# A change to a kernel

A Trainium2 kernel in Tile. Each change is traced through the code before it is run; then its result is given, and at the end why.

## The inputs

From the reference program:

~~~python
D_MODEL = 1024
BATCH = 1
SEQ = 512
DEPTH = 1
PLE_DIM = 256
ATTN_HEADS = 8
ATTN_KV_HEADS = 2
ATTN_HEAD_DIM = 64
ATTN_GROUPS = ATTN_HEADS // ATTN_KV_HEADS
WINDOW = 128
ATTN_BLOCK = 128
ROPE_THETA = 10000.0
DN_HEADS = 4
DN_HEAD_DIM = 128
DN_CONV = 4
DN_CHUNK = 64
D_FF = 4 * D_MODEL
EPS = 1e-6
ATTN_Q = ATTN_HEADS * ATTN_HEAD_DIM
ATTN_KV = ATTN_KV_HEADS * ATTN_HEAD_DIM
DN_W = DN_HEADS * DN_HEAD_DIM
MIX_WIDTH = ATTN_Q + DN_W
SPLIT_SIZES = (ATTN_Q, ATTN_KV, ATTN_KV, DN_W, DN_W, DN_W, DN_W, DN_HEADS, DN_HEADS)
D_IN = sum(SPLIT_SIZES)
CONV_CH = 3 * DN_W
RET_HEADS = 4
RET_DK = 128
RET_DV = 256
RET_CHUNK = 128
DIFF_HEADS = 4
DIFF_DK = 128
DIFF_DV = 256
Q_BLOCK = 128
N_GROUPS = 4
EXPERTS_PER_GROUP = 8
N_EXPERTS = 32
TOP_K = 2
D_EXPERT = 512
MOE_BLOCK = 128
RET_QK = 512
RET_V = 1024
DIFF_QK = 1024
DIFF_V = 1024
IN_OFFSETS = (512, 1024, 2048, 3072, 4096, 5120, 6144, 7168)
D_IN_2 = 8192
_drawn_inputs = setup_inputs
def setup_inputs(seed=0):
    out = dict(first_inputs(seed))
    for name, value in second_inputs(seed + 1).items():
        if name != "x":
            out[name + "_2"] = value
    return out
def setup_inputs(seed=0):
    import zlib
    import numpy as np
    out = dict(_drawn_inputs(seed))
    spreads = {}
    factors = {'sinks': 4.029,
     'norm_ple': 12.241,
     'lam_k2_2': 2.759,
     'diff_norm_2': 3.633,
     'b_router_expert_2': 3.697,
     'norm_final_2': 8.466,
     'b_router_group_2': 3.398}
    for name, (base, spread) in spreads.items():
        noise = np.random.default_rng([zlib.crc32(name.encode()), seed]).standard_normal(out[name].shape)
        drawn = base * np.exp(spread * noise) if base else spread * noise
        out[name] = __import__('jax').numpy.asarray(drawn.astype(out[name].dtype))
    for name, factor in factors.items():
        out[name] = (out[name] * factor).astype(out[name].dtype)
    return out
~~~

## The kernel

This version passes the check below. Parts that the changes do not touch are left out, as marked.

~~~python
from contextlib import ExitStack
import numpy as np
import concourse.bass as bass
import concourse.tile as tile
from concourse import mybir
from concourse._compat import with_exitstack
F32 = mybir.dt.float32
F32R = mybir.dt.float32r
I32 = mybir.dt.int32
AF = mybir.ActivationFunctionType
ALU = mybir.AluOpType
AX = mybir.AxisListType
PSUM = bass.MemoryType.PSUM
P = 128
S = 512
NT = S // P
D = 1024
KT = D // P
EPS = 1e-6
NEG = -1e30
NE = 32
DE = 512
BASE = 64
NSLOT = 2 * BASE + 512
BIG = 4096.0
_VECS = [("g_mix", 8), ("g_mlp", 8), ("g_ple", 8), ("g_fin", 8), ("g_mix2", 8), ("g_ffn2", 8),
         ("dn_norm", 1), ("diff_norm", 2), ("c", 8), ("conv", 48), ("lam", 4), ("sinks", 8),
         ("a_log", 16), ("dt_bias", 16), ("b_ada", 48), ("b_rt", 36)]
_VOFF = {}
# ... lines 30 to 33 left out
NVEC = _n
_CONSTS0 = [("ident", 128)]
_CONSTS1 = [("madd", 128), ("lev", 7 * 128), ("utri", 128), ("sel_last", 128), ("mask_s", 256)]
_CONSTSR = [("cos1", 512), ("sin1", 512)]
# ... lines 38 to 40 left out
def _offsets(spec):
    off, n = {}, 0
    for k, w in spec:
        off[k] = (n, w)
        n += w
    return off, n
_GROUPS = {"c0": _CONSTS0, "c1": _CONSTS1, "cr": _CONSTSR, "c3": _CONSTS3, "c2": _CONSTS2}
_COFF = {g: _offsets(spec) for g, spec in _GROUPS.items()}
_CGRP = {k: g for g, spec in _GROUPS.items() for k, _ in spec}
# ... lines 50 to 82 left out
    slots = np.concatenate([np.arange(BASE), np.arange(BASE + 512)]).astype(f32)
# ... lines 84 to 92 left out
def _wt(w):
    k, n = w.shape
    return np.ascontiguousarray(w.reshape(k // P, P, n // P, P).transpose(1, 2, 0, 3)).reshape(P, -1)
def _col(v):
    return v.reshape(-1, P).T
def _bc(v):
    v = np.asarray(v).reshape(1, -1)
    return np.broadcast_to(v, (P, v.shape[1]))
def _pack(I):
    A = {}
    I = {k: np.asarray(v) for k, v in I.items()}
# ... lines 104 to 123 left out
    rq, rk, rv, rg, dq, dk, dv, gr, gd = np.split(w2, [512, 1024, 2048, 3072, 4096, 5120, 6144, 7168], axis=1)
    parts = []
# ... lines 126 to 159 left out
    v["a_log"] = _bc(np.tile(I["a_log"][0], 4))
    v["dt_bias"] = _bc(np.tile(I["dt_bias"][0], 4))
# ... lines 162 to 168 left out
class K:
    def __init__(self, ctx, tc, T, out, dbg=None):
        self.out = out
        self.ctx, self.tc, self.nc, self.T = ctx, tc, tc.nc, T
        self.dbg = dbg or (lambda name, ap: None)
        self.cp = ctx.enter_context(tc.tile_pool(name="cp", bufs=1))
        self.ps = ctx.enter_context(tc.tile_pool(name="ps", bufs=4, space=PSUM))
        self.right = ctx.enter_context(ExitStack())
        self.wp = self.right.enter_context(self.pool("wp", "right"))
        self.hp = self.right.enter_context(self.pool("hp", "right"))
    def pool(self, name, side=None):
        return self.tc.tile_pool(name=name, bufs=1, side=side, reuse_waits="tile")
    def acc(self, name="acc"):
        return self.ps.tile([P, 512], F32, name=name, tag="acc", bufs=3)
    def pt(self, name="pt"):
        return self.ps.tile([P, 512], F32, name=name, tag="pt", bufs=4)
    def v(self, name, i=0, n=1):
        o = _VOFF[name][0]
        return self.vecs[:, o + i:o + i + n]
    def c(self, name, a=0, b=None):
        g = _CGRP[name]
        o, w = _COFF[g][0][name]
        return self.ct[g][:, o + a:o + (w if b is None else b)]
    def load_consts(self, pool, g):
        self.ct[g] = pool.tile([P, _COFF[g][1]], F32, name="ct_" + g)
        self.nc.scalar.dma_start(self.ct[g], self.T[g])
    def split(self, hi, lo, src, scale=None):
        nc = self.nc
        if scale is None:
            nc.scalar.activation(hi, src, AF.Copy)
            nc.vector.tensor_sub(lo, src, hi.bitcast(F32))
        else:
            nc.scalar.activation(hi, src, AF.Identity, scale=scale)
            nc.vector.scalar_tensor_tensor(lo, src, scale, hi.bitcast(F32), op0=ALU.mult, op1=ALU.subtract)
    def wchunk(self, ap):
        nc = self.nc
        raw = self.wp.tile([P, 1024], F32, name="wraw", bufs=4)
        hi = self.wp.tile([P, 1024], F32R, name="whi", bufs=3)
        lo = self.wp.tile([P, 1024], F32R, name="wlo", bufs=3)
        nc.sync.dma_start(raw, ap)
        self.split(hi, lo, raw)
        return hi, lo
    def wtile(self, name, i):
        return self.wchunk(self.T[name][:, i * 1024:(i + 1) * 1024])
    def mm3(self, ps, w, uh, ul, off=0, start=True, stop=True):
        nc = self.nc
        hi, lo = w
        n = len(uh)
        for k in range(n):
            ws = slice(off + k * P, off + (k + 1) * P)
            nc.tensor.matmul(ps, hi[:, ws], uh[k], start=(start and k == 0), stop=False)
            nc.tensor.matmul(ps, hi[:, ws], ul[k], start=False, stop=False)
            nc.tensor.matmul(ps, lo[:, ws], uh[k], start=False, stop=(stop and k == n - 1))
    def rsqrt(self, pool, src, m, scale, name):
        nc = self.nc
        ms = pool.tile([P, m], F32, name=name + "_ms", tag="rs_ms", bufs=2)
        r = pool.tile([P, m], F32, name=name + "_r", tag="rs_r", bufs=2)
        t = pool.tile([P, m], F32, name=name + "_t", tag="rs_t", bufs=2)
        o = pool.tile([P, m], F32, name=name, tag=name, bufs=1)
        nc.vector.tensor_scalar(ms, src, float(scale), EPS, op0=ALU.mult, op1=ALU.add)
        nc.scalar.activation(r, ms, AF.Ln)
        nc.scalar.activation(r, r, AF.Exp, scale=-0.5)
# ... lines 231 to 234 left out
        return o
    def rowsum(self, ps, acc):
        for j in range(NT):
            self.nc.tensor.matmul(ps[:, j:j + 1], acc[:, j * P:(j + 1) * P], self.ones[:, :1], start=True, stop=True)
    def rowbc(self, ps, col, n=NT):
        for j in range(n):
            self.nc.tensor.matmul(ps[:, j * P:(j + 1) * P], col[:, j:j + 1].to_broadcast([P, P]),
                                  self.c("ident"), start=True, stop=True)
    def transposes(self, ps, srcs, ident=None):
        for j, s in enumerate(srcs):
            self.nc.tensor.transpose(ps[:, j * P:(j + 1) * P], s, ident if ident is not None else self.c("ident"))
    def consts_in(self):
        nc, T = self.nc, self.T
        self.vecs = self.cp.tile([P, NVEC], F32, name="vecs")
        nc.scalar.dma_start(self.vecs, T["vecs"])
        self.ct = {}
        self.load_consts(self.cp, "c0")
        self.ones = self.cp.tile([P, P], F32, name="ones")
        nc.gpsimd.memset(self.ones, 1.0)
    def u_tiles(self):
        t = [[self.hp.tile([P, S], F32R, name=f"u{i}", tag="u", bufs=16) for i in range(KT)] for _ in range(2)]
        return t
    def first(self):
        nc, tc, T = self.nc, self.tc, self.T
        self.hT = [self.hp.tile([P, S], F32, name=f"hT{k}") for k in range(KT)]
        for k in range(KT):
            nc.scalar.dma_start(self.hT[k], T["xT"][:, k * S:(k + 1) * S])
        self.mod = self.cp.tile([P, 48], F32, name="modT")
        self.w_rt = self.hp.tile([P, KT * 36], F32, name="w_rt")
# ... lines 264 to 272 left out
    def norm_begin(self, gname, ap):
        nc = self.nc
        tmp = lambda n: ap.tile([P, S], F32, name=n, tag="tmp", bufs=6)
        uh, ul = self.u_tiles()
        ss = ap.tile([P, S], F32, name="ss")
# ... lines 278 to 283 left out
        ps = self.pt("ps_ss")
# ... lines 285 to 288 left out
        rb = ap.tile([P, S], F32, name="rb")
        nc.scalar.activation(rb, pb, AF.Copy)
        return uh, ul, rb
    def mixer1(self):
        nc, tc, T = self.nc, self.tc, self.T
        with ExitStack() as es:
            ap = es.enter_context(self.pool("m1"))
            tmp = lambda n, w=S: ap.tile([P, w], F32, name=n, tag="tmp", bufs=6)
            big = lambda n: ap.tile([P, S], F32, name=n, tag="g", bufs=10)
# ... lines 298 to 300 left out
            qkv = {n: ap.tile([P, 4, S], F32, name=n) for n in ("kT", "qT")}
            vb = ap.tile([P, 4, NT, P], F32, name="vb")
            gb = ap.tile([P, NT, 8], F32, name="gb")
# ... lines 304 to 306 left out
            def tile_(n):
                ps = self.acc()
                self.mm3(ps, self.wtile("w_in", n), uh, ul)
                return ps
# ... lines 311 to 315 left out
                nc.tensor.transpose(pg[:, c * 8:(c + 1) * 8], t8[0:8, c * P:(c + 1) * P], self.c("ident")[0:8, 0:8])
            nc.vector.tensor_copy(gb, pg[:, :32].rearrange("p (c x) -> p c x", c=NT))
            G = self.gates(ap, gb)
            def conv(ps, ch, dst):
                xp = tmp("xp", S + 3)
                nc.gpsimd.memset(xp[:, 0:3], 0.0)
                nc.vector.tensor_mul(xp[:, 3:], ps, rb)
                y = tmp("cy")
                cw = lambda j: self.v("conv", ch * 4 + j)
                nc.scalar.activation(y, xp[:, 0:S], AF.Identity, scale=cw(0))
                for j in range(1, 4):
                    nc.vector.scalar_tensor_tensor(y, xp[:, j:j + S], cw(j), y, op0=ALU.mult, op1=ALU.add)
                nc.scalar.activation(dst, y, AF.Silu)
# ... lines 329 to 389 left out
    def gates(self, ap, gb):
        nc = self.nc
        t = lambda n: ap.tile([P, NT, 4], F32, name=n)
# ... lines 393 to 395 left out
        nc.scalar.activation(beta, b_, AF.Exp, scale=-1.0)
# ... lines 397 to 401 left out
        nc.scalar.activation(y, y, AF.Exp, scale=-1.0)
# ... lines 403 to 416 left out
        gc = ap.tile([P, 16], F32, name="gc")
# ... lines 418 to 420 left out
        dl = ap.tile([P, 16], F32, name="dlast")
        nc.scalar.activation(dl, pl[:, 0:16], AF.Exp)
        kd = ap.tile([P, 16], F32, name="kdec")
        nc.vector.tensor_sub(kd, pl[:, 0:16], gc)
        nc.scalar.activation(kd, kd, AF.Exp)
        eg = ap.tile([P, 16], F32, name="egc")
        nc.scalar.activation(eg, gc, AF.Exp)
        bf = beta.rearrange("p c h -> p (c h)")
        be = ap.tile([P, 16], F32, name="begc")
        nc.vector.tensor_mul(be, bf, eg)
        return dict(beta=bf, gc=gc, dl=dl, kd=kd, be=be)
    def delta(self, ap, kT, qT, vb, G, z, dh, dl, big, tmp):
        nc = self.nc
        H = 4
        r4 = lambda t: t.rearrange("p (h c) -> p h c", h=H)
        bch = lambda cols: cols.unsqueeze(2).to_broadcast([P, H, P])
        S_ = None
        oT = [big("oT") for _ in range(H)]
        ident4 = self.c("ident").unsqueeze(1).to_broadcast([P, H, P])
        for c in range(NT):
            sl = slice(c * P, (c + 1) * P)
            w = lambda n, b=1: ap.tile([P, H, P], F32, name=n, bufs=b)
            x = lambda n: ap.tile([P, H, P], F32, name=n, tag="dw", bufs=6)
# ... lines 444 to 472 left out
            nc.vector.tensor_mul(kb, r4(pk2), bch(col("be")))
            nc.vector.tensor_mul(kd, r4(pk2), bch(col("kd")))
            lv = lambda i: self.c("lev", i * P, (i + 1) * P).unsqueeze(1).to_broadcast([P, H, P])
            U = w("U", 2)
# ... lines 477 to 483 left out
            for i in range(1, 7):
# ... lines 485 to 489 left out
                A = x("A")
# ... lines 491 to 503 left out
                U = U2
# ... lines 505 to 530 left out
            if c < NT - 1:
# ... lines 532 to 541 left out
                S_ = S2
# ... lines 543 to 556 left out
    def sliding(self, ap, akT, aqT, avT, dh, dl):
# ... lines 558 to 561 left out
        v = ap.tile([P, NT, P], F32, name="av")
        nc.scalar.activation(v, pv.rearrange("p (c d) -> p c d", c=NT), AF.Copy)
        col = lambda n: ap.tile([P, 4], F32, name=n, bufs=2)
        for n in range(NT):
# ... lines 566 to 569 left out
            for g in range(2):
# ... lines 571 to 573 left out
                s = ap.tile([P, 4, 256], F32, name="as", bufs=2)
# ... lines 575 to 591 left out
                for kt in range(nk // P):
                    pp = self.pt("pap")
                    self.transposes(pp, [s[:, i, kt * P:(kt + 1) * P] for i in range(4)])
                    pT = ap.tile([P, 512], F32, name="apT", tag="tmp", bufs=6)
# ... lines 596 to 603 left out
    def mlp(self):
        nc, tc, T = self.nc, self.tc, self.T
        with ExitStack() as es:
            ap = es.enter_context(self.pool("mlp"))
            uh, ul, rb = self.norm_begin("g_mlp", ap)
            sc = ap.tile([P, KT], F32, name="silu_c")
            nc.scalar.activation(sc, self.v("c", 0, KT), AF.Silu)
            pm = self.ps.tile([P, 512], F32, name="pmod", tag="pmod", bufs=1)
            def ada(j):
                acc = ap.tile([P, D], F32, name="adac", bufs=2)
                for kk in range(KT // 2):
                    raw = ap.tile([P, 2 * D], F32, name="adaw", bufs=2)
# ... lines 616 to 629 left out
            for c in range(4):
                ah, al = [], []
                for i in range(KT):
# ... lines 633 to 635 left out
                    t = ap.tile([P, S], F32, name="relu", tag="tmp", bufs=6)
                    nc.vector.scalar_tensor_tensor(t, ps, 0.0, rb, op0=ALU.max, op1=ALU.mult)
                    nc.scalar.activation(t, t, AF.Square)
                    h = ap.tile([P, S], F32R, name="ah", tag="act", bufs=20)
                    l = ap.tile([P, S], F32R, name="al", tag="act", bufs=20)
# ... lines 641 to 653 left out
    def ple(self):
        nc, tc, T = self.nc, self.tc, self.T
        with ExitStack() as es:
            ap = es.enter_context(self.pool("ple"))
            p = ap.tile([P, 2 * S], F32, name="pT")
            nc.scalar.dma_start(p, T["pT"])
            p2 = [ap.tile([P, 2 * S], F32R, name=f"p_{i}") for i in range(2)]
# ... lines 661 to 663 left out
            tmp = lambda n: ap.tile([P, S], F32, name=n, tag="tmp", bufs=6)
            s1 = ap.tile([P, S], F32, name="s1")
            s2 = ap.tile([P, S], F32, name="s2")
# ... lines 667 to 688 left out
            m = ap.tile([P, NT], F32, name="m2")
# ... lines 690 to 694 left out
            for r in (r1, r2):
                pb = self.pt("ps_rb")
                self.rowbc(pb, r)
                t = ap.tile([P, S], F32, name="rb12", bufs=2)
                nc.scalar.activation(t, pb, AF.Copy)
                rbs.append(t)
            gm = ap.tile([P, KT], F32, name="gm")
# ... lines 702 to 719 left out
    def rope_tables(self):
        nc = self.nc
        self.load_consts(self.p2, "c3")
        self.cs = self.p2.tile([P, S], F32, name="cs2")
        self.sn = self.p2.tile([P, S], F32, name="sn2")
        with ExitStack() as es:
            ap = es.enter_context(self.pool("rt"))
            pos = ap.tile([P, S], I32, name="pos")
            nc.scalar.dma_start(pos, self.T["pos"])
            a = ap.tile([P, S], F32, name="ang")
            q = ap.tile([P, S], F32, name="turns")
# ... lines 731 to 748 left out
    def mixer2(self):
        nc, tc, T = self.nc, self.tc, self.T
        uh, ul = self.u2
        H = 4
        scale = float(128.0 ** -0.5)
        with ExitStack() as es:
            ap = es.enter_context(self.pool("m2"))
            tmp = lambda n: ap.tile([P, S], F32, name=n, tag="tmp", bufs=6)
            big = lambda n: ap.tile([P, S], F32, name=n, tag="g", bufs=8)
            outs = lambda: [[ap.tile([P, S], F32R, name=f"o{i}", tag="o", bufs=16) for i in range(KT)]
                            for _ in range(2)]
            col = lambda n, m=4: ap.tile([P, m], F32, name=n, bufs=2)
            merged = [ap.tile([P, S], F32, name=f"mg{k}") for k in range(KT)]
            pos = [0]
            def tile_():
                ps = self.acc()
                self.mm3(ps, self.wtile("w_in2", pos[0]), uh, ul)
                pos[0] += 1
                return ps
            def values(name):
                ws = [self.wtile("w_in2", pos[0] + i) for i in range(2)]
                pos[0] += 2
                v = ap.tile([P, NT, 256], F32, name=name, tag="v", bufs=2)
# ... lines 772 to 784 left out
            def rope(name):
                ps = tile_()
                rot = tmp("rot")
                nc.scalar.activation(rot[0:64, :], ps[64:128, :], AF.Copy)
                nc.scalar.activation(rot[64:128, :], ps[0:64, :], AF.Copy)
                o = big(name)
                nc.vector.tensor_mul(o, ps, self.cs)
                nc.gpsimd.tensor_mul(rot, rot, self.sn)
                nc.vector.tensor_add(o, o, rot)
                return o
# ... lines 795 to 821 left out
            lp = ap.tile([P, 2], F32, name="lamp")
# ... lines 823 to 825 left out
            ls = ap.tile([P, 2], F32, name="lams")
            le = ap.tile([P, 2], F32, name="lame")
# ... lines 828 to 832 left out
            nlam = ap.tile([P, 1], F32, name="nlam")
            nc.vector.tensor_sub(nlam, lp[:, 1:2], lp[:, 0:1])
            nc.vector.tensor_scalar_add(nlam, nlam, -0.2)
            dnw = ap.tile([P, 2], F32, name="dnw")
            nc.vector.tensor_scalar_mul(dnw, self.v("diff_norm", 0, 2), 0.8)
            oh, ol = outs()
            for h in range(H):
# ... lines 840 to 842 left out
                aT = ap.tile([P, NT, S], F32, name="aT", tag="aT", bufs=2)
# ... lines 844 to 869 left out
            def project(name, first):
                for n in range(KT):
                    g = tmp("gate")
                    nc.scalar.activation(g, tile_(), AF.Sigmoid)
                    ps = self.acc()
                    self.mm3(ps, self.wtile(name, n), oh, ol)
                    if first:
                        nc.vector.tensor_mul(merged[n], g, ps)
                    else:
                        nc.vector.tensor_mul(g, g, ps)
                        nc.vector.tensor_add(merged[n], merged[n], g)
            project("w_diff_o", True)
            oh, ol = outs()
            for h in range(H):
# ... lines 884 to 890 left out
                sT = ap.tile([P, NT, S], F32, name="sT", tag="aT", bufs=2)
# ... lines 892 to 907 left out
            for n in range(KT):
                ps = self.acc()
                self.mm3(ps, self.wtile("w_out", n), oh, ol)
                nc.vector.scalar_tensor_tensor(self.hT[n], ps, g1[:, n:n + 1], self.hT[n], op0=ALU.mult, op1=ALU.add)
            for k in range(KT):
                self.dbg(f"x1_{k}", self.hT[k])
    def moe(self):
        nc, tc, T = self.nc, self.tc, self.T
        with ExitStack() as es:
            self.mo = es.enter_context(self.pool("mo"))
            dp = es.enter_context(tc.tile_pool(name="dram", bufs=1, space=bass.MemoryType.DRAM))
            self.h2d = dp.tile([S, D], F32, name="h2d")
            self.yd = dp.tile([2 * S, D], F32, name="yd")
            self.x1 = self.mo.tile([P, NT, D], F32, name="x1r")
            self.xg = [self.mo.tile([P, D], F32, name=f"xg{i}") for i in range(3)]
            for t in self.xg:
                nc.gpsimd.memset(t, 0.0)
            self.load_consts(self.mo, "c2")
            pre = es.enter_context(self.pool("pre"))
            self.wring = dict(raw=[pre] * 3, pair=[pre])
            self.nchunk = 0
            with ExitStack() as sc:
                rp = sc.enter_context(self.pool("route"))
                self.norm_rows(rp)
                self.route(rp)
                self.rows_x1()
            self.right.close()
            with ExitStack() as rs:
                rg = rs.enter_context(self.pool("ring", "right"))
                self.wring["raw"].append(rg)
                self.wring["pair"] += [rg] * 5
                for e in range(NE):
                    self.expert(e)
            self.final(es)
    def norm_rows(self, ap):
        nc = self.nc
        sp = lambda n: self.hp.tile([P, S], F32, name=n, tag="u", bufs=16)
        ss = sp("ss")
        for k in range(KT):
            sq = ss if k == 0 else sp("sq")
            nc.scalar.activation(sq, self.hT[k], AF.Square)
            if k:
                nc.gpsimd.tensor_add(ss, ss, sq)
        ps = self.pt("ps_ss")
        self.rowsum(ps, ss)
        r = self.rsqrt(ap, ps[:, :NT], NT, 1.0 / D, "r_ffn")
        pb = self.pt("ps_rb")
        self.rowbc(pb, r)
        gm = ap.tile([P, KT], F32, name="gm")
        sh2, sc2 = self.mod[:, 3 * KT:4 * KT], self.mod[:, 4 * KT:5 * KT]
        nc.vector.scalar_tensor_tensor(gm, sc2, 1.0, self.v("g_ffn2", 0, KT), op0=ALU.add, op1=ALU.mult)
        self.h2T = [sp(f"h2T{k}") for k in range(KT)]
        pl = self.ps.tile([P, 512], F32, name="plog", tag="pmod", bufs=1)
        for k in range(KT):
            h = self.h2T[k]
            nc.vector.scalar_tensor_tensor(h, self.hT[k], gm[:, k:k + 1], pb, op0=ALU.mult, op1=ALU.mult)
            nc.scalar.activation(h, h, AF.Identity, bias=sh2[:, k:k + 1])
            self.dbg(f"hf_{k}", h)
        for t in range(NT):
            for k in range(KT):
                nc.tensor.matmul(pl[:, t * 36:(t + 1) * 36], self.h2T[k][:, t * P:(t + 1) * P],
                                 self.w_rt[:, k * 36:(k + 1) * 36], start=(k == 0), stop=(k == KT - 1))
        self.lg = ap.tile([P, NT, 36], F32, name="lg")
        nc.vector.tensor_add(self.lg, pl[:, :NT * 36].rearrange("p (t x) -> p t x", t=NT),
                             self.v("b_rt", 0, 36).unsqueeze(1).to_broadcast([P, NT, 36]))
        for t in range(NT):
            for b in range(2):
                row = sp("h2row")
                pp = self.acc("ph2")
                self.transposes(pp, [self.h2T[4 * b + k][:, t * P:(t + 1) * P] for k in range(4)])
                nc.scalar.activation(row, pp, AF.Copy)
                nc.scalar.dma_start(self.h2d[t * P:(t + 1) * P, b * 512:(b + 1) * 512], row)
    def rows_x1(self):
        nc = self.nc
        for t in range(NT):
            for b in range(2):
                pp = self.acc("px1")
                self.transposes(pp, [self.hT[4 * b + k][:, t * P:(t + 1) * P] for k in range(4)])
                nc.scalar.activation(self.x1[:, t, b * 512:(b + 1) * 512], pp, AF.Copy)
    def route(self, ap):
        nc = self.nc
        V = nc.vector
        n = [0]
        def t(*shape):
            n[0] += 1
            return ap.tile([P] + list(shape), F32, name=f"rt{n[0]}")
# ... lines 994 to 1010 left out
        em, es = t(NT, 4, 8), t(NT, 8)
# ... lines 1012 to 1015 left out
        mi = ap.tile([P, NT, 8], mybir.dt.uint32, name="mi")
# ... lines 1017 to 1050 left out
        V.tensor_scalar(ne, tot, float(BASE), None, op0=ALU.is_gt)
        for i in range(1, 4):
            V.scalar_tensor_tensor(ne, tot, float(BASE + i * P), ne, op0=ALU.is_gt, op1=ALU.add)
        self.nex = self.mo.tile([1, NE], I32, name="nex")
# ... lines 1055 to 1061 left out
        for a in range(2 * NT):
            rh = ap.tile([P, NSLOT], F32, name="rh", bufs=2)
# ... lines 1064 to 1069 left out
        mo = self.mo
        self.ix, self.ia = [mo.tile([P, 5, NE], I32, name=x) for x in ("ix", "ia")]
        self.iw = mo.tile([P, 5, NE], F32, name="iw")
        for i, m in ((0, 4), (1, 1)):
            v = pb[i][:, :m * 96].rearrange("p (b f e) -> p b f e", b=m, f=3)
            bs = slice(4 * i, 4 * i + m)
            V.tensor_scalar_add(self.ix[:, bs], v[:, :, 0, :], BIG)
            V.tensor_scalar_add(self.ia[:, bs], v[:, :, 1, :], BIG)
            V.tensor_copy(self.iw[:, bs], v[:, :, 2, :])
    def echunk(self, e, c):
        nc = self.nc
        i = self.nchunk
        self.nchunk += 1
        rp, pp = self.wring["raw"], self.wring["pair"]
        rp, pp = rp[i % len(rp)], pp[i % len(pp)]
        nr, npair = self.wring["raw"].count(rp), self.wring["pair"].count(pp)
        raw = rp.tile([P, 2048], F32, name="eraw", bufs=nr)
        nc.sync.dma_start(raw, self.T["w_exp"][e, :, c, :])
        hi = pp.tile([P, 2048], F32R, name="ehi", bufs=npair)
        lo = pp.tile([P, 2048], F32R, name="elo", bufs=npair)
        for a in (0, 1024):
            self.split(hi[:, a:a + 1024], lo[:, a:a + 1024], raw[:, a:a + 1024])
        return hi, lo
    def gather(self, xg, idx, n):
        self.nc.gpsimd.indirect_dma_start(
            out=xg[0:n, :], out_offset=None, in_=self.h2d[:, :],
            in_offset=bass.IndirectOffsetOnAxis(ap=idx, axis=0), bounds_check=S - 1, oob_is_err=False)
    def scatter(self, y, idx, n):
        st = self.nc.gpsimd.indirect_dma_start(
            out=self.yd[:, :], out_offset=bass.IndirectOffsetOnAxis(ap=idx, axis=0), in_=y[0:n, :],
            in_offset=None, bounds_check=2 * S - 1, oob_is_err=False)
        return st
    def expert(self, e):
        nc, mo = self.nc, self.mo
        W = [self.echunk(e, c) for c in range(6)]
        tmp = lambda n: mo.tile([P, 512], F32, name=n, tag="etmp", bufs=4)
        xT_ = lambda n: mo.tile([P, KT, P], F32R, name=n, tag="xT", bufs=2)
        aT_ = lambda n: mo.tile([P, 4, P], F32R, name=n, tag="eaT", bufs=2)
        y_ = lambda: mo.tile([P, D], F32, name="ey", bufs=2)
        xg = self.xg[e % 2]
        self.gather(xg, self.ix[0:BASE, 0, e:e + 1], BASE)
        B2 = slice(BASE, P)
        B1 = slice(0, BASE)
        idb = self.c("ident")[B1, B1]
        def side(dst, ps, m):
            v = ps[:, :m * BASE].rearrange("p (k s) -> p k s", k=m)
            nc.scalar.activation(dst[:, :, B1], v, AF.Copy)
            nc.vector.tensor_sub(dst[:, :, B2], v, dst[:, :, B1].bitcast(F32))
        px = self.pt("pxT")
        for k in range(KT):
            nc.tensor.transpose(px[:, k * BASE:(k + 1) * BASE], xg[B1, k * P:(k + 1) * P], idb)
        xT = xT_("xT")
        side(xT, px, KT)
        hs = []
        for m in range(2):
            ps = self.acc("ph")
            for k in range(KT):
                w = W[2 * m + k // 4]
                ws = slice((k % 4) * 512, (k % 4 + 1) * 512)
                nc.tensor.matmul(ps, xT[:, k, :], w[0][:, ws], start=(k == 0), stop=False)
                nc.tensor.matmul(ps, xT[:, k, :], w[1][:, ws], start=False, stop=(k == KT - 1))
            h = tmp("eh")
            nc.scalar.activation(h[B1], ps[B2], AF.Copy)
            nc.vector.tensor_add(h[B1], h[B1], ps[B1])
            hs.append(h)
        nc.scalar.activation(hs[0][B1], hs[0][B1], AF.Silu)
        nc.gpsimd.tensor_mul(hs[0][B1], hs[0][B1], hs[1][B1])
        pa = self.pt("paT")
        for k in range(4):
            nc.tensor.transpose(pa[:, k * BASE:(k + 1) * BASE], hs[0][B1, k * P:(k + 1) * P], idb)
        aT = aT_("eaT")
        side(aT, pa, 4)
        y = y_()
        iw = self.iw[:, 0, e:e + 1]
        for b in range(2):
            ps = self.acc("py")
            for k in range(4):
                w = W[4 + k // 2]
                ws = slice((k % 2) * 1024 + b * 512, (k % 2) * 1024 + (b + 1) * 512)
                nc.tensor.matmul(ps, aT[:, k, :], w[0][:, ws], start=(k == 0), stop=False)
                nc.tensor.matmul(ps, aT[:, k, :], w[1][:, ws], start=False, stop=(k == 3))
            t = tmp("ey2")
            nc.scalar.activation(t[B1], ps[B2], AF.Identity, scale=iw[B2])
            nc.vector.scalar_tensor_tensor(y[B1, b * 512:(b + 1) * 512], ps[B1], iw[B1], t[B1], op0=ALU.mult,
                                           op1=ALU.add)
        self.scatter(y, self.ia[0:BASE, 0, e:e + 1], BASE)
        rv = nc.values_load(self.nex[0:1, e:e + 1], min_val=0, max_val=4)
        with self.tc.If(rv > 0):
            with self.tc.For_i(0, rv, 1) as blk:
                ii = mo.tile([P, 2], I32, name="ii")
                wc = mo.tile([P, 1], F32, name="wc")
                fl = lambda a: a.rearrange("p b e -> p (b e)")[:, bass.ds(blk * NE + (NE + e), 1)]
                nc.vector.tensor_copy(ii[:, 0:1], fl(self.ix))
                nc.vector.tensor_copy(ii[:, 1:2], fl(self.ia))
                nc.vector.tensor_copy(wc, fl(self.iw))
                xg = self.xg[2]
                self.gather(xg, ii[:, 0:1], P)
                xh, xl = xT_("xTh"), xT_("xTl")
                for b in range(2):
                    px = self.pt("pxT2")
                    self.transposes(px, [xg[:, (4 * b + k) * P:(4 * b + k + 1) * P] for k in range(4)])
                    v = px.rearrange("p (k s) -> p k s", k=4)
                    self.split(xh[:, 4 * b:4 * b + 4, :], xl[:, 4 * b:4 * b + 4, :], v)
                hs = []
                for m in range(2):
                    ps = self.acc("ph2")
                    for k in range(KT):
                        w = W[2 * m + k // 4]
                        ws = slice((k % 4) * 512, (k % 4 + 1) * 512)
                        nc.tensor.matmul(ps, xh[:, k, :], w[0][:, ws], start=(k == 0), stop=False)
                        nc.tensor.matmul(ps, xl[:, k, :], w[0][:, ws], start=False, stop=False)
                        nc.tensor.matmul(ps, xh[:, k, :], w[1][:, ws], start=False, stop=(k == KT - 1))
                    hs.append(ps)
                s = tmp("es2")
                nc.scalar.activation(s, hs[0], AF.Silu)
                nc.vector.tensor_mul(s, s, hs[1])
                pa = self.pt("paT2")
                self.transposes(pa, [s[:, k * P:(k + 1) * P] for k in range(4)])
                ah, al = aT_("eaTh"), aT_("eaTl")
                self.split(ah, al, pa.rearrange("p (k s) -> p k s", k=4))
                y = y_()
                for b in range(2):
                    ps = self.acc("py2")
                    for k in range(4):
                        w = W[4 + k // 2]
                        ws = slice((k % 2) * 1024 + b * 512, (k % 2) * 1024 + (b + 1) * 512)
                        nc.tensor.matmul(ps, ah[:, k, :], w[0][:, ws], start=(k == 0), stop=False)
                        nc.tensor.matmul(ps, al[:, k, :], w[0][:, ws], start=False, stop=False)
                        nc.tensor.matmul(ps, ah[:, k, :], w[1][:, ws], start=False, stop=(k == 3))
                    nc.vector.tensor_scalar_mul(y[:, b * 512:(b + 1) * 512], ps, wc)
                self.scatter(y, ii[:, 1:2], P)
    def final(self, es):
        nc, T = self.nc, self.T
        ap = es.enter_context(self.pool("fin", "right"))
        nf = ap.tile([P, D], F32, name="nfrow")
        nc.scalar.dma_start(nf, T["rows"])
        g2 = ap.tile([P, D], F32, name="g2row")
        for b in range(2):
            pg = self.pt("pg2")
            self.rowbc(pg, self.mod[:, 5 * KT + 4 * b:5 * KT + 4 * b + 4], 4)
            nc.scalar.activation(g2[:, b * 512:(b + 1) * 512], pg, AF.Copy)
        yv = self.yd[:, :].rearrange("(t p k) d -> t p (k d)", p=P, k=2)
        for t in range(NT):
            y = ap.tile([P, 2 * D], F32, name="yrow", bufs=4)
            nc.sync.dma_start(y, yv[t])
            a = y[:, 0:D]
            nc.vector.tensor_add(a, a, y[:, D:])
            nc.gpsimd.tensor_mul(a, a, g2)
            nc.vector.tensor_add(a, a, self.x1[:, t, :])
            ss = ap.tile([P, 1], F32, name="fss", bufs=2)
            nc.scalar.activation(y[:, D:], a, AF.Square, accum_out=ss)
            r = self.rsqrt(ap, ss, 1, 1.0 / D, f"r_out{t}")
            nc.vector.scalar_tensor_tensor(a, a, r, nf, op0=ALU.mult, op1=ALU.mult)
            nc.scalar.dma_start(self.out[t * P:(t + 1) * P, :], a)
@with_exitstack
def kernel_body(ctx, tc, T, out, dbg=None, stop=None):
    k = K(ctx, tc, T, out, dbg)
    k.consts_in()
    k.first()
def kernel(**inputs):
    import concourse.bacc as bacc
    from concourse.bass_utils import run_bass_kernel_spmd
    arrays = {"in_" + k: v for k, v in _pack(inputs).items()}
    nc = bacc.Bacc("TRN2", target_bir_lowering=False, num_devices=1)
    T = {k[3:]: nc.dram_tensor(k, a.shape, mybir.dt.from_np(a.dtype), kind="ExternalInput").ap()
         for k, a in arrays.items()}
    out = nc.dram_tensor("out_0", (S, D), F32, kind="ExternalOutput").ap()
    with tile.TileContext(nc) as tc:
        kernel_body(tc, T, out)
    r = run_bass_kernel_spmd(nc, [arrays], core_ids=[0])
    return np.asarray(r.results[0]["out_0"]).reshape(1, S, D)
~~~

## The check

Each version is built for the chip and then run in the instruction-level simulator with its race detector on. The run must end, and the outputs must be finite and agree with the reference within bounds. A version can fail by a data race, a semaphore race, a deadlock, NaN or inf, wrong values, a read of memory that it has not written, or a refusal by the build. The simulator fills memory that was never written with NaN and refuses most reads of bytes that still belong to an earlier tile. Tile gives a tile its slot at its first write; tiles of one tag take their slots in the order in which the code first writes them, while other ready work may be reordered; a deadlock over slots is found when the kernel is built. The race detector takes semaphore waits and drains, with what follows from them, as order. Queue order serves between TensorE's matmuls and transposes, except in the row-tile case below; on another engine it does not order a compute instruction's write after an earlier compute instruction's read, whatever the distance. It also counts as data races, when nothing orders them, two engines on one PSUM bank and 32-partition quadrant, reads included; two matmuls from different row tiles of one tiling mode into one bank and quadrant; and two Pool instructions in which different Q7 cores both read or both write the same 16 partitions, the cores being counted from each operand's start partition. A wait on an engine's compute instruction covers its earlier compute instructions. Most reads of SBUF or PSUM bytes last written under another tensor's name are refused, padding included.

## Change 1, to the kernel above

~~~diff
--- before.py
+++ after.py
@@ -914,31 +914,64 @@
     def moe(self):
         nc, tc, T = self.nc, self.tc, self.T
         with ExitStack() as es:
-            self.mo = es.enter_context(self.pool("mo"))
+            mo = self.mo = es.enter_context(self.pool("mo"))
             dp = es.enter_context(tc.tile_pool(name="dram", bufs=1, space=bass.MemoryType.DRAM))
             self.h2d = dp.tile([S, D], F32, name="h2d")
             self.yd = dp.tile([2 * S, D], F32, name="yd")
-            self.x1 = self.mo.tile([P, NT, D], F32, name="x1r")
-            self.xg = [self.mo.tile([P, D], F32, name=f"xg{i}") for i in range(3)]
+            self.x1 = mo.tile([P, NT, D], F32, name="x1r")
+            self.xg = [mo.tile([P, D], F32, name=f"xg{i}") for i in range(2)]
             for t in self.xg:
                 nc.gpsimd.memset(t, 0.0)
-            self.load_consts(self.mo, "c2")
             pre = es.enter_context(self.pool("pre"))
-            self.wring = dict(raw=[pre] * 3, pair=[pre])
-            self.nchunk = 0
+            self.seq = [(0, c) for c in range(4)]
+            for e in range(NE):
+                self.seq += [(e + 1, c) for c in range(4)] if e + 1 < NE else []
+                self.seq += [(e, c) for c in (4, 5)]
+            self.rawp = [pre] * 4
+            self.raws, self.pairs, self.W = [], [], {}
+            for _ in range(4):
+                self.eload()
             with ExitStack() as sc:
                 rp = sc.enter_context(self.pool("route"))
+                self.load_consts(rp, "c2")
                 self.norm_rows(rp)
                 self.route(rp)
                 self.rows_x1()
             self.right.close()
             with ExitStack() as rs:
+                post = rs.enter_context(self.pool("post"))
                 rg = rs.enter_context(self.pool("ring", "right"))
-                self.wring["raw"].append(rg)
-                self.wring["pair"] += [rg] * 5
-                for e in range(NE):
-                    self.expert(e)
+                self.pairp = [rg] * 5 + [post]
+                self.axp = [rg, post]
+                self.experts()
             self.final(es)
+    def eload(self):
+        i = len(self.raws)
+        if i < len(self.seq):
+            e, c = self.seq[i]
+            pool = self.rawp[i % len(self.rawp)]
+            raw = pool.tile([P, 2048], F32, name="eraw", bufs=self.rawp.count(pool))
+            self.nc.sync.dma_start(raw, self.T["w_exp"][e, :, c, :])
+            self.raws.append(raw)
+    def econv(self):
+        nc = self.nc
+        i = len(self.pairs)
+        if i == len(self.seq):
+            return
+        pool = self.pairp[i % len(self.pairp)]
+        n = self.pairp.count(pool)
+        hi = pool.tile([P, 2048], F32R, name="ehi", bufs=n)
+        lo = pool.tile([P, 2048], F32R, name="elo", bufs=n)
+        raw = self.raws[i]
+        cut = 1664
+        for a in (0, 1024):
+            nc.scalar.activation(hi[:, a:a + 1024], raw[:, a:a + 1024], AF.Copy)
+            b = min(a + 1024, cut)
+            nc.vector.tensor_sub(lo[:, a:b], raw[:, a:b], hi[:, a:b].bitcast(F32))
+        nc.gpsimd.tensor_sub(lo[:, cut:], raw[:, cut:], hi[:, cut:].bitcast(F32))
+        self.pairs.append((hi, lo))
+        self.W[self.seq[i]] = (hi, lo)
+        self.eload()
     def norm_rows(self, ap):
         nc = self.nc
         sp = lambda n: self.hp.tile([P, S], F32, name=n, tag="u", bufs=16)
@@ -1076,20 +1109,6 @@
             V.tensor_scalar_add(self.ix[:, bs], v[:, :, 0, :], BIG)
             V.tensor_scalar_add(self.ia[:, bs], v[:, :, 1, :], BIG)
             V.tensor_copy(self.iw[:, bs], v[:, :, 2, :])
-    def echunk(self, e, c):
-        nc = self.nc
-        i = self.nchunk
-        self.nchunk += 1
-        rp, pp = self.wring["raw"], self.wring["pair"]
-        rp, pp = rp[i % len(rp)], pp[i % len(pp)]
-        nr, npair = self.wring["raw"].count(rp), self.wring["pair"].count(pp)
-        raw = rp.tile([P, 2048], F32, name="eraw", bufs=nr)
-        nc.sync.dma_start(raw, self.T["w_exp"][e, :, c, :])
-        hi = pp.tile([P, 2048], F32R, name="ehi", bufs=npair)
-        lo = pp.tile([P, 2048], F32R, name="elo", bufs=npair)
-        for a in (0, 1024):
-            self.split(hi[:, a:a + 1024], lo[:, a:a + 1024], raw[:, a:a + 1024])
-        return hi, lo
     def gather(self, xg, idx, n):
         self.nc.gpsimd.indirect_dma_start(
             out=xg[0:n, :], out_offset=None, in_=self.h2d[:, :],
@@ -1099,105 +1118,148 @@
             out=self.yd[:, :], out_offset=bass.IndirectOffsetOnAxis(ap=idx, axis=0), in_=y[0:n, :],
             in_offset=None, bounds_check=2 * S - 1, oob_is_err=False)
         return st
-    def expert(self, e):
+    def experts(self):
         nc, mo = self.nc, self.mo
-        W = [self.echunk(e, c) for c in range(6)]
+        B1, B2 = slice(0, BASE), slice(BASE, P)
+        idb = self.c("ident")[B1, B1]
         tmp = lambda n: mo.tile([P, 512], F32, name=n, tag="etmp", bufs=4)
-        xT_ = lambda n: mo.tile([P, KT, P], F32R, name=n, tag="xT", bufs=2)
-        aT_ = lambda n: mo.tile([P, 4, P], F32R, name=n, tag="eaT", bufs=2)
-        y_ = lambda: mo.tile([P, D], F32, name="ey", bufs=2)
-        xg = self.xg[e % 2]
-        self.gather(xg, self.ix[0:BASE, 0, e:e + 1], BASE)
-        B2 = slice(BASE, P)
-        B1 = slice(0, BASE)
-        idb = self.c("ident")[B1, B1]
+        st = {}
         def side(dst, ps, m):
             v = ps[:, :m * BASE].rearrange("p (k s) -> p k s", k=m)
             nc.scalar.activation(dst[:, :, B1], v, AF.Copy)
             nc.vector.tensor_sub(dst[:, :, B2], v, dst[:, :, B1].bitcast(F32))
-        px = self.pt("pxT")
-        for k in range(KT):
-            nc.tensor.transpose(px[:, k * BASE:(k + 1) * BASE], xg[B1, k * P:(k + 1) * P], idb)
-        xT = xT_("xT")
-        side(xT, px, KT)
-        hs = []
-        for m in range(2):
-            ps = self.acc("ph")
+        def fetch(e):
+            xg = self.xg[e % 2]
+            self.gather(xg, self.ix[B1, 0, e:e + 1], BASE)
+            px = self.pt("pxT")
             for k in range(KT):
-                w = W[2 * m + k // 4]
-                ws = slice((k % 4) * 512, (k % 4 + 1) * 512)
-                nc.tensor.matmul(ps, xT[:, k, :], w[0][:, ws], start=(k == 0), stop=False)
-                nc.tensor.matmul(ps, xT[:, k, :], w[1][:, ws], start=False, stop=(k == KT - 1))
-            h = tmp("eh")
-            nc.scalar.activation(h[B1], ps[B2], AF.Copy)
-            nc.vector.tensor_add(h[B1], h[B1], ps[B1])
-            hs.append(h)
-        nc.scalar.activation(hs[0][B1], hs[0][B1], AF.Silu)
-        nc.gpsimd.tensor_mul(hs[0][B1], hs[0][B1], hs[1][B1])
-        pa = self.pt("paT")
-        for k in range(4):
-            nc.tensor.transpose(pa[:, k * BASE:(k + 1) * BASE], hs[0][B1, k * P:(k + 1) * P], idb)
-        aT = aT_("eaT")
-        side(aT, pa, 4)
-        y = y_()
-        iw = self.iw[:, 0, e:e + 1]
-        for b in range(2):
-            ps = self.acc("py")
+                nc.tensor.transpose(px[:, k * BASE:(k + 1) * BASE], xg[B1, k * P:(k + 1) * P], idb)
+            xT = mo.tile([P, KT, P], F32R, name="xT", bufs=2)
+            side(xT, px, KT)
+            st[e] = dict(xT=xT)
+        def a_mm(e):
+            hs = []
+            for m in range(2):
+                ps = self.acc("ph")
+                for k in range(KT):
+                    w = self.W[e, 2 * m + k // 4]
+                    ws = slice((k % 4) * 512, (k % 4 + 1) * 512)
+                    nc.tensor.matmul(ps, st[e]["xT"][:, k, :], w[0][:, ws], start=(k == 0), stop=False)
+                    nc.tensor.matmul(ps, st[e]["xT"][:, k, :], w[1][:, ws], start=False, stop=(k == KT - 1))
+                h = tmp("eh")
+                nc.scalar.activation(h[B1], ps[B2], AF.Copy)
+                nc.vector.tensor_add(h[B1], h[B1], ps[B1])
+                if m == 0:
+                    nc.scalar.activation(h[B1], h[B1], AF.Silu)
+                hs.append(h)
+            nc.vector.tensor_mul(hs[0][B1], hs[0][B1], hs[1][B1])
+            st[e]["a"] = hs[0]
+        def a_tr(e):
+            pa = self.pt("paT")
             for k in range(4):
-                w = W[4 + k // 2]
-                ws = slice((k % 2) * 1024 + b * 512, (k % 2) * 1024 + (b + 1) * 512)
-                nc.tensor.matmul(ps, aT[:, k, :], w[0][:, ws], start=(k == 0), stop=False)
-                nc.tensor.matmul(ps, aT[:, k, :], w[1][:, ws], start=False, stop=(k == 3))
-            t = tmp("ey2")
-            nc.scalar.activation(t[B1], ps[B2], AF.Identity, scale=iw[B2])
-            nc.vector.scalar_tensor_tensor(y[B1, b * 512:(b + 1) * 512], ps[B1], iw[B1], t[B1], op0=ALU.mult,
-                                           op1=ALU.add)
-        self.scatter(y, self.ia[0:BASE, 0, e:e + 1], BASE)
-        rv = nc.values_load(self.nex[0:1, e:e + 1], min_val=0, max_val=4)
-        with self.tc.If(rv > 0):
-            with self.tc.For_i(0, rv, 1) as blk:
-                ii = mo.tile([P, 2], I32, name="ii")
-                wc = mo.tile([P, 1], F32, name="wc")
-                fl = lambda a: a.rearrange("p b e -> p (b e)")[:, bass.ds(blk * NE + (NE + e), 1)]
-                nc.vector.tensor_copy(ii[:, 0:1], fl(self.ix))
-                nc.vector.tensor_copy(ii[:, 1:2], fl(self.ia))
-                nc.vector.tensor_copy(wc, fl(self.iw))
-                xg = self.xg[2]
-                self.gather(xg, ii[:, 0:1], P)
-                xh, xl = xT_("xTh"), xT_("xTl")
-                for b in range(2):
-                    px = self.pt("pxT2")
-                    self.transposes(px, [xg[:, (4 * b + k) * P:(4 * b + k + 1) * P] for k in range(4)])
-                    v = px.rearrange("p (k s) -> p k s", k=4)
-                    self.split(xh[:, 4 * b:4 * b + 4, :], xl[:, 4 * b:4 * b + 4, :], v)
-                hs = []
-                for m in range(2):
-                    ps = self.acc("ph2")
-                    for k in range(KT):
-                        w = W[2 * m + k // 4]
-                        ws = slice((k % 4) * 512, (k % 4 + 1) * 512)
-                        nc.tensor.matmul(ps, xh[:, k, :], w[0][:, ws], start=(k == 0), stop=False)
-                        nc.tensor.matmul(ps, xl[:, k, :], w[0][:, ws], start=False, stop=False)
-                        nc.tensor.matmul(ps, xh[:, k, :], w[1][:, ws], start=False, stop=(k == KT - 1))
-                    hs.append(ps)
-                s = tmp("es2")
-                nc.scalar.activation(s, hs[0], AF.Silu)
-                nc.vector.tensor_mul(s, s, hs[1])
-                pa = self.pt("paT2")
-                self.transposes(pa, [s[:, k * P:(k + 1) * P] for k in range(4)])
-                ah, al = aT_("eaTh"), aT_("eaTl")
-                self.split(ah, al, pa.rearrange("p (k s) -> p k s", k=4))
-                y = y_()
-                for b in range(2):
-                    ps = self.acc("py2")
-                    for k in range(4):
-                        w = W[4 + k // 2]
-                        ws = slice((k % 2) * 1024 + b * 512, (k % 2) * 1024 + (b + 1) * 512)
-                        nc.tensor.matmul(ps, ah[:, k, :], w[0][:, ws], start=(k == 0), stop=False)
-                        nc.tensor.matmul(ps, al[:, k, :], w[0][:, ws], start=False, stop=False)
-                        nc.tensor.matmul(ps, ah[:, k, :], w[1][:, ws], start=False, stop=(k == 3))
-                    nc.vector.tensor_scalar_mul(y[:, b * 512:(b + 1) * 512], ps, wc)
-                self.scatter(y, ii[:, 1:2], P)
+                nc.tensor.transpose(pa[:, k * BASE:(k + 1) * BASE], st[e]["a"][B1, k * P:(k + 1) * P], idb)
+            aT = mo.tile([P, 4, P], F32R, name="eaT", bufs=2)
+            side(aT, pa, 4)
+            st[e]["aT"] = aT
+        def b_mm(e):
+            aT = st[e]["aT"]
+            y = mo.tile([P, D], F32, name="ey", bufs=2)
+            iw = self.iw[:, 0, e:e + 1]
+            for b in range(2):
+                ps = self.acc("py")
+                for k in range(4):
+                    w = self.W[e, 4 + k // 2]
+                    ws = slice((k % 2) * 1024 + b * 512, (k % 2) * 1024 + (b + 1) * 512)
+                    nc.tensor.matmul(ps, aT[:, k, :], w[0][:, ws], start=(k == 0), stop=False)
+                    nc.tensor.matmul(ps, aT[:, k, :], w[1][:, ws], start=False, stop=(k == 3))
+                t = tmp("ey2")
+                nc.scalar.activation(t[B1], ps[B2], AF.Identity, scale=iw[B2])
+                nc.vector.scalar_tensor_tensor(y[B1, b * 512:(b + 1) * 512], ps[B1], iw[B1], t[B1], op0=ALU.mult,
+                                               op1=ALU.add)
+            self.scatter(y, self.ia[B1, 0, e:e + 1], BASE)
+        ax = [p.tile([P, 4 * 512], F32, name="ax") for p in self.axp]
+        def slot_col(table, blk, e, dst):
+            nc.vector.tensor_copy(dst, table.rearrange("p b e -> p (b e)")[:, bass.ds(blk * NE + (NE + e), 1)])
+        def parts(src, m, n):
+            out = [mo.tile([P, m, P], F32R, name=n + x, tag=n, bufs=2) for x in "hl"]
+            return out
+        def x_a(e):
+            rv = nc.values_load(self.nex[0:1, e:e + 1], min_val=0, max_val=4)
+            st[e]["rv"] = rv
+            with self.tc.If(rv > 0):
+                with self.tc.For_i(0, rv, 1) as blk:
+                    ii = mo.tile([P, 1], I32, name="ii")
+                    slot_col(self.ix, blk, e, ii)
+                    xg = mo.tile([P, D], F32, name="ey", bufs=2)
+                    nc.gpsimd.memset(xg, 0.0)
+                    self.gather(xg, ii[:, 0:1], P)
+                    xh, xl = parts(xg, KT, "xT")
+                    for b in range(2):
+                        px = self.pt("pxT2")
+                        self.transposes(px, [xg[:, (4 * b + k) * P:(4 * b + k + 1) * P] for k in range(4)])
+                        v = px.rearrange("p (k s) -> p k s", k=4)
+                        self.split(xh[:, 4 * b:4 * b + 4, :], xl[:, 4 * b:4 * b + 4, :], v)
+                    hs = []
+                    for m in range(2):
+                        ps = self.acc("ph2")
+                        for k in range(KT):
+                            w = self.W[e, 2 * m + k // 4]
+                            ws = slice((k % 4) * 512, (k % 4 + 1) * 512)
+                            nc.tensor.matmul(ps, xh[:, k, :], w[0][:, ws], start=(k == 0), stop=False)
+                            nc.tensor.matmul(ps, xl[:, k, :], w[0][:, ws], start=False, stop=False)
+                            nc.tensor.matmul(ps, xh[:, k, :], w[1][:, ws], start=False, stop=(k == KT - 1))
+                        hs.append(ps)
+                    s = tmp("es2")
+                    nc.scalar.activation(s, hs[0], AF.Silu)
+                    nc.vector.tensor_mul(s, s, hs[1])
+                    pa = self.pt("paT2")
+                    self.transposes(pa, [s[:, k * P:(k + 1) * P] for k in range(4)])
+                    nc.vector.tensor_copy(ax[e % 2][:, bass.ds(blk * 512, 512)], pa)
+        def x_b(e):
+            with self.tc.If(st[e]["rv"] > 0):
+                with self.tc.For_i(0, st[e]["rv"], 1) as blk:
+                    ii = mo.tile([P, 1], I32, name="ii")
+                    wc = mo.tile([P, 1], F32, name="wc")
+                    slot_col(self.ia, blk, e, ii)
+                    slot_col(self.iw, blk, e, wc)
+                    s = tmp("es2")
+                    nc.vector.tensor_copy(s, ax[e % 2][:, bass.ds(blk * 512, 512)])
+                    ah, al = parts(s, 4, "eaT")
+                    self.split(ah, al, s.rearrange("p (k s) -> p k s", k=4))
+                    y = mo.tile([P, D], F32, name="ey", bufs=2)
+                    for b in range(2):
+                        ps = self.acc("py2")
+                        for k in range(4):
+                            w = self.W[e, 4 + k // 2]
+                            ws = slice((k % 2) * 1024 + b * 512, (k % 2) * 1024 + (b + 1) * 512)
+                            nc.tensor.matmul(ps, ah[:, k, :], w[0][:, ws], start=(k == 0), stop=False)
+                            nc.tensor.matmul(ps, al[:, k, :], w[0][:, ws], start=False, stop=False)
+                            nc.tensor.matmul(ps, ah[:, k, :], w[1][:, ws], start=False, stop=(k == 3))
+                        nc.vector.tensor_scalar_mul(y[:, b * 512:(b + 1) * 512], ps, wc)
+                    self.scatter(y, ii[:, 0:1], P)
+        fetch(0)
+        self.econv()
+        self.econv()
+        for e in range(NE + 1):
+            if e < NE:
+                self.econv()
+                self.econv()
+                a_mm(e)
+            if e:
+                self.econv()
+                self.econv()
+            if e < NE:
+                x_a(e)
+            if e:
+                b_mm(e - 1)
+            if e < NE:
+                a_tr(e)
+            if e + 1 < NE:
+                self.econv()
+                self.econv()
+                fetch(e + 1)
+            if e:
+                x_b(e - 1)
     def final(self, es):
         nc, T = self.nc, self.T
         ap = es.enter_context(self.pool("fin", "right"))
~~~

### Trace

1. The hunks in order.
- `moe`: `xg` drops from 3 to 2 tiles and "c2" moves into pool "route". `pre` holds four `eraw` slots and no pair. A chunk order `seq`, a new left pool `post`, `pairp = [rg] * 5 + [post]` and `axp = [rg, post]` appear.
- `eload`/`econv`: DMA into `eraw` (tag by name, 4 slots), conversion into `ehi`/`elo`. The subtraction is split at column 1664 between VectorE and GpSimd.
- `echunk` is removed.
- `expert` becomes `experts`: `fetch`, `a_mm`, `a_tr`, `b_mm`, `x_a`, `x_b`, pipelined over experts. Tags touched in `mo`: "xT" (2), "eaT" (2), "ey" (2), "etmp" (4), "ii", "wc". In PSUM: "acc" (3) and "pt" (4). New tiles: `ax`.

2. Space in the expert phase, in bytes per partition.
- `cp`, from its printed tiles: 235 floats padded to 960, then 512 + 512 + 192 = 2176.
- `mo`: x1 16384, xg 8192, nex 128, ix/ia/iw 1920, etmp 8192, xT 8192, eaT 4096, ey 8192, ii and wc 64; total 55360.
- `pre` 32768, `post` 16384 + 8192 = 24576, `ring` 5 * 16384 + 8192 = 90112.
- The sum is 204992 against about 208 KiB, or about 212,800, so the printed pools fit with about 7,800 to spare. Whether `p2` is still open in `moe` is not printed. In the route phase `pre` shrinks by 8192 and `mo` by one `xg`, so that phase only gains room.

3. Does `econv` give each consumer its chunk? `seq` starts (0,0..3), (1,0..3), (0,4), (0,5), (2,0..3), (1,4), (1,5).
- Two calls before the loop and two at e=0 convert (0,0..3) before `a_mm(0)`. The end of e=0 gives (1,0), (1,1).
- e=1 gives (1,2), (1,3), then `a_mm(1)`, then (0,4), (0,5), then `b_mm(0)`. Its end gives (2,0), (2,1).
- At e=31 the calls give (31,2), (31,3), (30,4), (30,5). At e=32 they give (31,4), (31,5). The total is 4 + 31*4 + 64 = 192, the length of `seq`.
Every key of `self.W` exists when read.

4. Is a pair slot reused before its last reader is in the code? Pair i lies in slot i mod 6.
- Pairs 6 and 7, (1,2) and (1,3), replace 0 and 1, whose last reader `x_a(0)` is earlier.
- Pairs 10 and 11 replace 4 and 5 = (1,0), (1,1), last read by `x_a(1)`, also earlier.
- Pairs 14 and 15 = (1,4), (1,5) at e=2 replace 8 and 9 = (0,4), (0,5), last read by `x_b(0)` at the end of e=1.
The order is consistent. It also means that `b_mm(1)`, which reads pairs 14 and 15, cannot run until `x_b(0)` has released pairs 8 and 9.

5. Raw slots: four `eload` calls first, then one at the end of each `econv`, after that chunk's readers. Load 4 takes the slot of raw 0, just converted. Closed.

6. Are the split subtractions legal and complete? For a=0, b=1024; for a=1024, b = min(2048, 1664) = 1664. GpSimd takes 1664 to 2048. All operands are SBUF, so the Trainium skill's ban on GpSimd access to PSUM is not touched, and the columns are covered once.

7. Tag "xT", two slots. `fetch(0)` writes one, and `a_mm(0)` is its last reader. `x_a(0)` then takes two for `xh`, `xl`. `fetch(1)` comes after `x_a(0)`, `a_mm(1)` reads it, and `x_a(1)` takes two. No "xT" tile is live across an `x_a`, because `fetch(e + 1)` follows it. Closed by that order.

8. Tag "eaT", two slots. `a_tr` uses `aT = mo.tile([P, 4, P], F32R, name="eaT", bufs=2)`. `parts(s, 4, "eaT")` uses `name=n + x, tag=n, bufs=2`, so `tag="eaT"`. Does the untagged tile share that tag? The list `hT` is made in one comprehension in a `bufs=1` pool, with names `hT{k}` and all eight live, so an untagged tile is keyed by its name. The three kinds share two slots.

9. First trips of "eaT" in code order.
- e=0: `a_tr(0)` writes aT0 into one slot. `x_b` is skipped (`if e:`).
- e=1: `b_mm(0)` reads aT0 and is its last reader, so that slot frees. `a_tr(1)` writes aT1. Then `fetch(2)`, then `x_b(0)`.
- `x_b(0)` runs `ah, al = parts(s, 4, "eaT")` and `self.split(ah, al, ...)`. `ah` can take the free slot. `al` needs a second one, and the only other slot holds aT1.
- aT1's last reader is `b_mm(1)`, at e=2, after `x_b(0)` in the code.

10. Can `b_mm(1)` be brought forward to free aT1? It reads `self.W[1, 4]` and `self.W[1, 5]`, which are pairs 14 and 15. By step 4 these need the slots of pairs 8 and 9, and those are still read inside `x_b(0)` by `w = self.W[e, 4 + k // 2]` with e=0. So `x_b(0)` waits for `b_mm(1)` for a slot, and `b_mm(1)` waits for `x_b(0)` for its weights. The "acc" tag adds a second edge: `ps` of `x_b(0)` is first written before `ps` of `b_mm(1)`. The conditional is scheduled as one unit as well, so nothing outside can run between `ah` and `al`.

11. Does it depend on whether overflow blocks exist at run time? The tiles are allocated while the build schedules the body of `tc.If`, whatever `rv` turns out to be, so input values do not matter. For comparison, the old `expert` took its two "eaT" tiles after the `py` matmuls had read `aT`, with no other expert's `aT` in flight. The pipelining removed that.

12. Does a middle trip differ? At e=16, `a_tr(16)` writes aT16, then `x_b(15)` wants two slots with aT16 live until `b_mm(16)` at e=17. The situation is the same. Only e=32 is free of it, because `a_tr` is skipped there.

13. Remaining places, briefly.
- "etmp" has four slots. `eh` of m=0 lives from `a_mm(e)` to `a_tr(e)`, with `es2` and two `ey2` in between, so at most a few are live. Closed.
- "ey": the `xg` in `x_a` and each `y` end their life in their own function. Closed.
- "acc" (3) and "pt" (4): no `ps` survives its function, and `ph2` holds two. Closed.
- `memset(xg, 0.0)` covers rows that the gather skips. Closed.
- `ax[e % 2]` is written by `x_a(e)` and read by `x_b(e)` under the same `rv`. With `x_a(e + 1)` in between, the other buffer is used. `x_a(e + 2)` follows `x_b(e)`. The first write of `ax` is inside a loop; how the builder treats that for a tile read outside is not printed.

14. Weighing. The space sum of the printed pools closes in step 2, and the chunk order closes in steps 3 to 5. The first write of `ax` is a possible question only. The "eaT" cycle is certain on every schedule. At e=1 `aT` of expert 1 holds one of two slots while `x_b(0)` needs both, and the release lies behind `x_b(0)` through the weight ring. The forecast is a slot deadlock, found when the kernel is built.

Verdict before the run: it deadlocks (chance of passing: 4 in 100).

### Result

The version deadlocked.

~~~text
DeadlockException: Deadlock detected!
Tile eaTh_11200 (needed by I-11181, BassTileConditionalBlock from kernel.py::1219) is waiting for a slot of tag 'eaT' of pool 'mo' (bufs=2); only 1 of that tag's slots is held (by eaT_11145), but this control-flow block can't start until as many are free as its body uses.
Tile ehi_11296 (needed by I-11298, InstActivation from kernel.py::968) is waiting for a slot of tag 'ehi' (without tag= or offset=, a tile's tag is its name) of pool 'ring' (bufs=5); all of that tag's slots are held by ehi_10985, ehi_10994, ehi_11148, ehi_11236, ehi_11245.
Tile eraw_11303 (needed by I-11304, InstDMACopy from kernel.py::954) is waiting for a slot of tag 'eraw' (without tag= or offset=, a tile's tag is its name) of pool 'pre' (bufs=4); all of that tag's slots are held by eraw_11155, eraw_11164, eraw_11243, eraw_11252.
Tile ehi_11468 (needed by I-11470, InstActivation from kernel.py::968) is waiting for a slot of tag 'ehi' (without tag= or offset=, a tile's tag is its name) of pool 'post' (bufs=1); all of that tag's slots are held by ehi_11157.
If the tiles on a line above must be live at the same time, raise bufs= for their tag or give some of them another tag.
  line 1299, in kernel: with tile.TileContext(nc) as tc:
~~~

## Why change 1 failed

Another version passed the same check. Against the failing version:

~~~diff
--- before.py
+++ after.py
@@ -1158,7 +1158,7 @@
             pa = self.pt("paT")
             for k in range(4):
                 nc.tensor.transpose(pa[:, k * BASE:(k + 1) * BASE], st[e]["a"][B1, k * P:(k + 1) * P], idb)
-            aT = mo.tile([P, 4, P], F32R, name="eaT", bufs=2)
+            aT = mo.tile([P, 4, P], F32R, name="eaT", bufs=3)
             side(aT, pa, 4)
             st[e]["aT"] = aT
         def b_mm(e):
@@ -1180,8 +1180,8 @@
         ax = [p.tile([P, 4 * 512], F32, name="ax") for p in self.axp]
         def slot_col(table, blk, e, dst):
             nc.vector.tensor_copy(dst, table.rearrange("p b e -> p (b e)")[:, bass.ds(blk * NE + (NE + e), 1)])
-        def parts(src, m, n):
-            out = [mo.tile([P, m, P], F32R, name=n + x, tag=n, bufs=2) for x in "hl"]
+        def parts(m, n, bufs):
+            out = [mo.tile([P, m, P], F32R, name=n + x, tag=n, bufs=bufs) for x in "hl"]
             return out
         def x_a(e):
             rv = nc.values_load(self.nex[0:1, e:e + 1], min_val=0, max_val=4)
@@ -1193,7 +1193,7 @@
                     xg = mo.tile([P, D], F32, name="ey", bufs=2)
                     nc.gpsimd.memset(xg, 0.0)
                     self.gather(xg, ii[:, 0:1], P)
-                    xh, xl = parts(xg, KT, "xT")
+                    xh, xl = parts(KT, "xT", 2)
                     for b in range(2):
                         px = self.pt("pxT2")
                         self.transposes(px, [xg[:, (4 * b + k) * P:(4 * b + k + 1) * P] for k in range(4)])
@@ -1224,7 +1224,7 @@
                     slot_col(self.iw, blk, e, wc)
                     s = tmp("es2")
                     nc.vector.tensor_copy(s, ax[e % 2][:, bass.ds(blk * 512, 512)])
-                    ah, al = parts(s, 4, "eaT")
+                    ah, al = parts(4, "eaT", 3)
                     self.split(ah, al, s.rearrange("p (k s) -> p k s", k=4))
                     y = mo.tile([P, D], F32, name="ey", bufs=2)
                     for b in range(2):
~~~

The message reports a cycle over the tag 'eaT' of pool 'mo', which has two slots. In the trip e=1 the code calls `a_tr(1)`, which writes `aT = mo.tile([P, 4, P], F32R, name="eaT", bufs=2)`, and then `x_b(0)`, whose body takes two tiles of that tag in `ah, al = parts(s, 4, "eaT")`. The message states the deciding rule: the control-flow block "can't start until as many are free as its body uses". It needs two; one is held by eaT_11145, likely the tile of expert 1.

That tile is released after `b_mm(1)`, which reads `self.W[1, 4]` and `self.W[1, 5]`. These are pairs 14 and 15, in the slots of pairs 8 and 9, that is (0,4) and (0,5), and `x_b(0)` still has to read those. The 'ehi' line of pool 'ring', with five slots held, and the 'eraw' line fit this stalled weight ring.

The repair raises the tag to three slots, in `bufs=3` at `a_tr` and in `parts(4, "eaT", 3)`. One tile of the next expert and both tiles of the block then fit together, which cures the cycle. The passed `bufs` argument keeps "xT" at two; dropping `src` is inert.

On a chip. The build stops while the instructions are being ordered, so no program exists and nothing reaches a chip.

The trace in hindsight. Steps 8 to 10 decided it: the shared tag, the two slots `x_b(0)` needs, and the weight ring that keeps `b_mm(1)` behind it. The message confirms the whole-block rule that step 10 gives only as "scheduled as one unit".

Step 9's "`ah` can take the free slot" is false: the block does not start until both slots are free, so `ah` takes none. Step 12's "Only e=32 is free of it" is false too: at e=0 `x_b` is skipped, as step 9 says, so that trip is also free of it.

Step 3's 192, and the pair slots of step 4, recount correctly. Step 2's sum of 204992 also recounts, and the passing version fits with one more 2048-byte slot. The doubt in step 13 about the first write of `ax` inside a loop is settled for the check: those lines stand unchanged in the passing version.

To carry over. When a loop over experts is software-pipelined, count for each tag the tiles still live from the next expert plus all that a conditional block's body takes at once. Then check whether the holder's release itself lies behind that block.
